# A change to a kernel

A Trainium2 kernel in raw Bass. Each change is traced through the code before it is run; then its result is given, and at the end why.

## The inputs

From the reference program:

~~~python
D_MODEL = 2048
BATCH = 1
SEQ = 256
DEPTH = 1
DEC_BATCH = 8
DEC_SEQ = 4
PAST_LEN = 2048
PAGE_SIZE = 128
HG_HEADS = 16
HG_DK = 128
HG_DV = 128
HG_CHUNK = 32
GDN_QK_HEADS = 16
GDN_V_HEADS = 32
GDN_DK = 128
GDN_DV = 128
GDN_CHUNK = 64
CONV_W = 4
D_FF = 4 * D_MODEL
NORM_EPS = 1e-6
HG_W = HG_HEADS * HG_DK
HG_VW = HG_HEADS * HG_DV
GDN_QK_W = GDN_QK_HEADS * GDN_DK
GDN_V_W = GDN_V_HEADS * GDN_DV
CONV_CH = 2 * GDN_QK_W + GDN_V_W
GDN_SCALE = GDN_DK ** -0.5
IN_SPLITS = (HG_W, HG_W, HG_VW, HG_VW, GDN_QK_W, GDN_QK_W, GDN_V_W, GDN_V_W, GDN_V_HEADS, GDN_V_HEADS, D_MODEL, D_MODEL)
N_IN = 4 * HG_W + 2 * GDN_QK_W + 2 * GDN_V_W + 2 * GDN_V_HEADS + 2 * D_MODEL
kernel_name = "hybrid_hgrn2_gdn_decoder_step"
_drawn_inputs = setup_inputs
def setup_inputs(seed: int = 0) -> dict:
    key = jax.random.key(seed)
    ks = jax.random.split(key, 24)
    f32 = jnp.float32
    def nrm(k, shape, scale):
        return jax.random.normal(k, shape, f32) * scale
    dt = jnp.exp(jax.random.uniform(ks[14], (DEPTH, GDN_V_HEADS), f32, math.log(1e-3), math.log(1e-1)))
    return {
        "x_prompt": nrm(ks[0], (BATCH, SEQ, D_MODEL), 1.0),
        "x_sample": nrm(ks[1], (DEC_BATCH, DEC_SEQ, D_MODEL), 1.0),
        "state_hgrn": nrm(ks[2], (DEPTH, DEC_BATCH, HG_HEADS, HG_DK, HG_DV), 0.5),
        "state_gdn": nrm(ks[3], (DEPTH, DEC_BATCH, GDN_V_HEADS, GDN_DK, GDN_DV), 0.1),
        "cache_conv": nrm(ks[4], (DEPTH, DEC_BATCH, CONV_W - 1, CONV_CH), 1.0),
        "c_prompt": nrm(ks[5], (BATCH, D_MODEL), 1.0),
        "c_sample": nrm(ks[6], (DEC_BATCH, D_MODEL), 1.0),
        "lb_logits": nrm(ks[7], (DEPTH + 1, HG_W), 0.1),
        "w_ada": nrm(ks[8], (DEPTH, D_MODEL, 6 * D_MODEL), 0.5 * D_MODEL ** -0.5),
        "b_ada": nrm(ks[9], (DEPTH, 6 * D_MODEL), 0.02),
        "norm_g": 1.0 + nrm(ks[10], (DEPTH, 4, D_MODEL), 0.02),
        "w_in": nrm(ks[11], (DEPTH, D_MODEL, N_IN), D_MODEL ** -0.5),
        "conv_w": nrm(ks[12], (DEPTH, CONV_W, CONV_CH), CONV_W ** -0.5),
        "A_log": jnp.log(jax.random.uniform(ks[13], (DEPTH, GDN_V_HEADS), f32, 1.0, 16.0)),
        "dt_bias": dt + jnp.log(-jnp.expm1(-dt)),
        "hg_norm_g": 1.0 + nrm(ks[15], (DEPTH, HG_DV), 0.02),
        "gdn_norm_g": 1.0 + nrm(ks[16], (DEPTH, GDN_DV), 0.02),
        "w_out_hg": nrm(ks[17], (DEPTH, HG_VW, D_MODEL), HG_VW ** -0.5),
        "w_out_gdn": nrm(ks[18], (DEPTH, GDN_V_W, D_MODEL), GDN_V_W ** -0.5),
        "w_o": nrm(ks[19], (DEPTH, D_MODEL, D_MODEL), D_MODEL ** -0.5),
        "w_up": nrm(ks[20], (DEPTH, D_MODEL, D_FF), D_MODEL ** -0.5),
        "w_down": nrm(ks[21], (DEPTH, D_FF, D_MODEL), D_FF ** -0.5),
    }
def setup_inputs(seed=0):
    import zlib
    import numpy as np
    out = dict(_drawn_inputs(seed))
    spreads = {}
    factors = {}
    for name, (base, spread) in spreads.items():
        noise = np.random.default_rng([zlib.crc32(name.encode()), seed]).standard_normal(out[name].shape)
        drawn = base * np.exp(spread * noise) if base else spread * noise
        out[name] = jnp.asarray(drawn.astype(out[name].dtype))
    for name, factor in factors.items():
        out[name] = (out[name] * factor).astype(out[name].dtype)
    return out
~~~

## The kernel

This version passes the check below. Parts that the changes do not touch are left out, as marked.

~~~python
from contextlib import ExitStack
import concourse.bass as bass
from concourse import mybir
F32 = mybir.dt.float32
F32R = mybir.dt.float32r
ALU = mybir.AluOpType
ACT = mybir.ActivationFunctionType
TABLE_SET = "natural_log_exp_and_others"
P = 128
RAW = 8
SPLIT = 4
PK = 4
AHEAD = 3
EPS = 1e-6
SIGNALS = (
# ... lines 16 to 18 left out
    "chunk_exp tab_made "
    "hi_made lo_made piece_used acc_free0 acc_free1 "
    "h_qexp h_qden h_qrec h_sc h_fden h_frec h_f h_k h_ln h_scan h_diff h_e h_decayed h_decayed_p "
# ... lines 22 to 28 stand in the diff
    "t_den t_out t_stored0 t_stored1 t_in0 t_in1 t_s2 t_s3 m_hi m_lo w_sum w_ss w_ln w_rs w_h w_hsq "
    "w_xin0 w_xin1 w_clear w_t2 w_xturned b_lo b_hi y_turned y_out y_stored"
).split()
COUNTS_ON = {
    "g_d": "h_turned", "g_kk": "h_ds", "g_l1": "h_ss", "g_uts": "h_o", "g_ss": "h_qexp", "g_ssln": "h_ln",
    "g_rs": "h_gexp", "g_qkt": "h_tok", "g_qpt": "h_sq", "g_ex": "h_ssln", "g_wcp": "h_rs", "g_ocp": "h_e",
    "g_cw": "h_qden", "g_part": "h_qrec", "g_cden": "h_gden", "g_crec": "h_grec", "g_zden": "h_fden",
    "g_zrec": "h_frec", "g_sc": "h_sc", "g_tokv": "h_f", "g_tokqk": "h_k", "g_a": "h_scan", "g_qkm": "h_diff",
    "g_u1": "h_decayed", "g_oadd": "h_at", "g_ot1": "h_t1", "g_out": "h_out", "g_gr": "h_spread",
    "g_tokd": "h_decayed_p", "g_vt": "h_olo", "f_hi": "m_hi", "f_lo": "m_lo", "w_t1": "t_s3", "b_tmp": "t_s2",
    "f_sq": "b_lo",
}
EARLIER = 16
def atleast0(count):
    return max(count, 0) if isinstance(count, int) else count
class At:
# ... lines 45 to 49 left out
    def slot(self, k, ring):
# ... lines 51 to 57 left out
def hybrid_layer(nc, x_prompt, x_sample, state_hgrn, state_gdn, cache_conv, c_prompt, c_sample, lb_logits,
# ... lines 59 to 61 left out
    TP, D = x_prompt.shape[1:]
    NB, TS = x_sample.shape[:2]
    NS = NB * TS
    T = TP + NS
# ... lines 66 to 69 left out
    HC, GC = 32, 64
# ... lines 71 to 112 left out
    with ExitStack() as ctx:
        def scoped(stack):
            def sb(name, shape, dt=F32):
                return stack.enter_context(nc.sbuf_tensor(name, shape, dt))
            return sb
        sb = scoped(ctx)
        sg = {n: ctx.enter_context(nc.semaphore(n)) for n in SIGNALS}
# ... lines 120 to 144 left out
        with ExitStack() as front:
# ... lines 146 to 150 left out
            with ExitStack() as part:
# ... lines 152 to 167 left out
                gxs = sb("gxs", [NS, NB, GH])
                bgs = sb("bgs", [P, 576])
            with ExitStack() as part:
# ... lines 171 to 173 left out
                hsq, hrs, ht1, hof = (sb(f"h_{n}", [P, T]) for n in ("sq", "rs", "t1", "of"))
                hD = sb("h_D", [P, 2, T])
# ... lines 176 to 185 stand in the diff
                hsc = sb("h_sc", [P, 2])
        UW = 3 + TP + NB * (3 + TS)
        CW = UW - 3
        with ExitStack() as part:
# ... lines 190 to 197 left out
            gtq = sb("g_tq", [P, 3, P])
            gtk = sb("g_tk", [P, 3, P])
            gbv = sb("g_bv", [P, 3, 2, P])
            gbek = sb("g_bek", [P, 3, 2, P])
            gkl = sb("g_kl", [P, 3, 2, P])
            gqp = sb("g_qp", [P, 3, 2, P])
            gvn = gqp
            gqT = sb("g_qT", [P, T])
            gkT = sb("g_kT", [P, T])
            gqpT = sb("g_qpT", [P, 2, TP])
# ... lines 208 to 223 left out
            gQW = sb("g_QW", [P, 2, NB, 2, TS])
# ... lines 225 to 231 stand in the diff
            gn1 = sb("g_n1", [P, 2, T])
# ... lines 233 to 235 left out
            gsc = sb("g_sc", [P, 2, 27])
# ... lines 237 to 254 left out
        acc = [ctx.enter_context(nc.psum_tensor(f"acc{i}", [P, 512], F32)) for i in range(2)]
        R = {b: ctx.enter_context(nc.psum_tensor(f"bank{b}", [P, 512], F32)) for b in range(2, 8)}
# ... lines 257 to 272 left out
        def _(sp):
# ... lines 274 to 292 left out
            def slab(at, k, weights, row, col):
                for h in range(2):
# ... lines 295 to 302 left out
                    sp.dma_start(raw[:, s:s + 2].rearrange("p a k c -> p (a k) c"),
                                 weights[:, bass.ds(k0, 8) if not isinstance(k0, int) else slice(k0, k0 + 8),
                                         bass.ds(col, P)]).then_inc(raw_in[s // 2], 16)
# ... lines 306 to 347 left out
            def store_y(n):
                for k in range(2):
                    sp.wait_ge(sg["y_out"], 2 * n + k + 1)
                    col = bass.ds(n * (2 * P) + k * P, P)
                    sp.dma_start(y_prompt[0].rearrange("(a p) d -> p a d", p=P)[:, :, col], ytok[:, k, 0:2, :]).then_inc(sg["y_stored"], 16)
                    sp.dma_start(y_sample.rearrange("b t d -> (b t) d")[:, col], ytok[0:NS, k, 2, :]).then_inc(sg["y_stored"], 16)
# ... lines 354 to 359 left out
            sp.wait_ge(sg["g_tail_stored"], 96 * GJ)
        M_WA, M_WB1, M_GB, M_WB2 = KT, 2 * KT, 3 * KT, 4 * KT
        @block.tensor
        def _(pe):
# ... lines 364 to 399 left out
            for j in range(KT):
# ... lines 401 to 404 left out
                turn(bank[:, TP:T], xs[:, j * P:(j + 1) * P], ident[0:NS, 0:NS]).then_inc(sg["x_turned"], 1)
# ... lines 406 to 423 left out
            for a in range(3):
                rows_ = P if a < 2 else NS
# ... lines 426 to 436 left out
            def hgrn_steps(s, n):
                if s == 0:
# ... lines 439 to 445 left out
                    turn(R[3][0:NS, 0:P], hX[:, 3, TP:T], ident[:, :])
                    turn(R[3][0:NS, P:2 * P], hi_[:, TP:T], ident[:, :])
                    for a in range(2):
                        mm(R[4][:, a * P:(a + 1) * P], hX[:, 1, a * P:(a + 1) * P], hX[:, 0, a * P:(a + 1) * P], start=True, stop=True)
                    mm(R[4][0:NS, TP:T], hX[:, 1, TP:T], hX[:, 0, TP:T], start=True, stop=True).then_inc(sg["h_turned"], 1)
                if s == 8:
                    pe.wait_ge(sg["h_tok"], n + 1)
# ... lines 453 to 456 left out
                    for a in range(2):
                        last = mm(R[2 + a][:, :], htoks[:, 0, :], hiXs[:, 4 * a:4 * a + 4, :].rearrange("p c v -> p (c v)"),
                                  start=True, stop=True)
                    last.then_inc(sg["h_ds"], 1)
                if s == 15:
# ... lines 462 to 464 left out
                    pe.wait_ge(sg["h_t1"], n)
# ... lines 466 to 472 stand in the diff
                    for b in range(NB):
                        last = mm(R[7][:, TP + b * TS:TP + (b + 1) * TS], hS0[:, b, :], hX[:, 2, TP + b * TS:TP + (b + 1) * TS],
                                  start=False, stop=(b == NB - 1), skip_group_check=True)
# ... lines 476 to 496 left out
            def delta_first(s, j):
# ... lines 498 to 503 left out
                if s == 42:
# ... lines 505 to 513 left out
                    last.then_inc(sg["g_turned"], 1)
                    for k in range(4):
                        last = turn(R[6][0:27, k * P:(k + 1) * P], gtail[:, k, :], ident[:, :])
# ... lines 517 to 523 stand in the diff
                    for bank, src in ((R[7], lambda a: gtq[:, a]), (R[4], lambda a: gtk[:, a]),
                                      (R[6], lambda a: gqp[:, a, 0]), (R[5], lambda a: gqp[:, a, 1])):
                        for a in range(2):
                            turn(bank[:, a * P:(a + 1) * P], src(a), ident[:, :])
                        last = turn(bank[:, TP:T], src(2)[0:NS], ident[0:NS, 0:NS])
                    last.then_inc(sg["g_qk_turned"], 1)
# ... lines 530 to 538 left out
            def delta_second(s, n, halos):
                if s == 2:
# ... lines 541 to 547 left out
                    mm(R[5][0:NS, 160:192], gkT[:, TP:T], gqT[:, TP:T], start=True, stop=True).then_inc(sg["g_kk"], 1)
# ... lines 549 to 568 left out
                if s in (8, 12, 16, 20, 24):
# ... lines 570 to 582 left out
                        for e in range(2):
                            last = mm(R[4][0:NS, e * NS:(e + 1) * NS], gTs[:, e, :], gPUs[:, e, :], start=True, stop=True)
# ... lines 585 to 590 stand in the diff
                    for e in range(2):
                        last = mm(R[7][:, 64 + e * NS:64 + (e + 1) * NS], gbv[0:NS, 2, e, :], gUs[:, e, :], start=True, stop=True)
                    last.then_inc(sg["g_uts"], 1)
                if s == 13:
                    pe.wait_ge(sg["g_qw"], n + 1)
                    pe.wait_ge(sg["g_s0"], 32 * (n + 1))
                    for e in range(2):
                        for b in range(NB):
# ... lines 599 to 606 left out
                if s in (19, 25):
                    e = (s - 19) // 6
                    pe.wait_ge(sg["g_vx"], 2 * n + e + 1)
                    pe.wait_ge(sg["g_qws"], n + 1)
# ... lines 611 to 617 stand in the diff
                    pe.wait_ge(sg["g_unew"], 5 * n + 5)
                    pe.wait_ge(sg["g_tnew"], 4 * n + 4)
                    for p in range(4):
                        mm(R[3][:, p * P:(p + 1) * P], gbek[:, p // 2, p % 2, :], gUi[:, p, :], start=True, stop=True)
                    for p in range(4):
                        bank = (R[2], R[6])[p // 2]
                        last = mm(bank[:, (p % 2) * P:(p % 2 + 1) * P], gUi[:, p, :], gbv[:, p // 2, p % 2, :], start=(p % 2 == 0),
                                  stop=False, skip_group_check=True)
                    last.then_inc(sg["g_w"], 1)
                if s in (29, 33, 37, 40):
# ... lines 628 to 631 left out
                    a, r0, col = c // 2, GC * (c % 2), 2 * P * (c % 2)
                    for e in range(2):
                        last = mm(R[5][:, col + e * P:col + (e + 1) * P], gkl[r0:r0 + GC, a, e, :], gvn[r0:r0 + GC, a, e, :],
                                  start=True, stop=True, skip_group_check=True)
                    last.then_inc(sg["g_ds"], 1)
# ... lines 637 to 646 left out
                if s == 41:
# ... lines 648 to 658 left out
                    last.then_inc(sg["g_o"], 1)
# ... lines 660 to 697 left out
            def token_turn(n):
                for k in range(2):
# ... lines 700 to 703 left out
                    turn(R[3 + k][:, TP:T], xrow[0:NS, k, 2, :], ident[0:NS, 0:NS]).then_inc(sg["w_xturned"], 1)
# ... lines 705 to 718 left out
            def result_turn(n):
                for k in range(2):
# ... lines 721 to 724 left out
                    turn(R[3 + k][0:NS, 2 * P:3 * P], tu[:, k, TP:T], ident[:, :]).then_inc(sg["y_turned"], 1)
# ... lines 726 to 730 left out
        def _(act):
# ... lines 732 to 735 left out
            f(ce[:, 0, 16:16 + P], R[3][:, P:2 * P], ACT.Exp, scale=-1.0).then_inc(sg["c_exp"], 1)
# ... lines 737 to 745 left out
            f(xss[:, 1, :], xss[:, 0, :], ACT.Ln, scale=1.0 / D, bias=eps[:, :]).then_inc(sg["pro_act"], 1)
            act.wait_ge(sg["pro_act"], 4)
            f(xss[:, 2, :], xss[:, 1, :], ACT.Exp, scale=-0.5).then_inc(sg["x_rs"], 1)
            def ada(n):
                for k in range(2):
# ... lines 751 to 753 left out
                    f(modrow[:, k, :], acc[k][0:NC, :], ACT.Copy).then_inc(sg["ada_rows"], 1)
            repeat(act, ada, ADA_BLOCKS // 2)
            for j in range(KT):
                act.wait_ge(sg["a_tmp"], j + 1)
                f(ahi[:, j, :], atmp[:, j % 2, :], ACT.Copy).then_inc(sg["a_hi"], 1)
            def split_hi(at, k):
                k += AHEAD
                s, r = at.slot(k, SPLIT), at.slot(k, RAW)
                act.wait_ge(raw_in[r // 2], ADA_LOADS + at.loads_done(k))
                act.wait_ge(sg["piece_used"], atleast0(at.pieces_before(k) - SPLIT + 1))
                f(whi[:, s], raw[:, r], ACT.Copy).then_inc(sg["hi_made"], 1)
# ... lines 765 to 773 left out
            f(bg[0:GH, 1, :], acc[0][0:GH, 0:T], ACT.Exp, scale=-1.0).then_inc(sg["beta_exp"], 1)
# ... lines 775 to 785 left out
            def hgrn_own(at, s, i):
                if s == 8:
                    slab_done(at, 0)
                    act.wait_ge(sg["h_gden"], i)
                    f(he[:, :], acc[at.bank(0)][:, 0:T], ACT.Exp, scale=-1.0).then_inc(sg["h_qexp"], 1)
                if s == 16:
                    slab_done(at, 1)
                    act.wait_ge(sg["h_qden"], i + 1)
                    f(he[:, :], acc[at.bank(1)][:, 0:T], ACT.Exp,
                      scale=-1.0).then_inc(sg[f"acc_free{at.bank(1)}"], 1)
# ... lines 796 to 798 left out
                if s == 22:
# ... lines 800 to 804 left out
                    f(hE[:, 1, :], hD[:, 0, :], ACT.Exp, scale=-1.0)
                    f(hE[:, 2, :], hG[:, :], ACT.Exp)
                    f(hE[:, 3, :], hD[:, 1, :], ACT.Exp).then_inc(sg["h_e"], 1)
                if s == 24:
                    slab_done(at, 2)
                    act.wait_ge(sg["h_turned"], i)
                    f(hi_[:, :], acc[at.bank(2)][:, 0:T], ACT.Copy).then_inc(sg[f"acc_free{at.bank(2)}"], 1)
                if s == 32:
                    slab_done(at, 3)
                    act.wait_ge(sg["h_fden"], i + 1)
                    f(he[:, :], acc[at.bank(3)][:, 0:T], ACT.Exp, scale=-1.0).then_inc(sg["h_gexp"], 1)
            def hgrn_prev(s, n):
                if s == 1:
# ... lines 818 to 824 stand in the diff
                    f(hsq[:, :], R[7][:, 0:T], ACT.Square).then_inc(sg["h_sq"], 1)
                if s == 20:
                    act.wait_ge(sg["h_ss"], n + 1)
                    act.wait_ge(sg["h_t1"], n)
                    f(hse[:, :], R[4][:, 0:T], ACT.Ln, scale=1.0 / P, bias=eps[:, :]).then_inc(sg["h_ssln"], 1)
                    act.wait_ge(sg["h_ssln"], n + 1)
                    f(hrs[:, :], hse[:, :], ACT.Exp, scale=-0.5).then_inc(sg["h_rs"], 1)
                if s == 23:
                    act.wait_ge(sg["h_out"], n + 1)
                    f(ohi[:, n, :] if isinstance(n, int) else ohi[:, bass.ds(n, 1), :].squeeze(1), hof[:, :], ACT.Copy).then_inc(sg["h_ohi"], 1)
            def hgrn(at, i, n):
                for s in range(33):
                    if s % 2 == 0 and s < 32:
                        split_hi(at, s // 2)
                    if n is not None:
# ... lines 840 to 843 left out
            def gate(at, k, g):
                slab_done(at, k)
                act.wait_ge(sg["t_out"], atleast0(g - 1))
                f(pa[:, k % 2, :], acc[at.bank(k)][:, 0:T], ACT.Exp,
                  scale=-1.0).then_inc(sg[f"acc_free{at.bank(k)}"], 1)
# ... lines 849 to 865 left out
            def delta_own(at, s, j):
                if s in (8, 16, 24, 32):
                    k = s // 8 - 1
                    slab_done(at, k)
                    act.wait_ge(sg["g_tail"], j)
                    src = acc[at.bank(k)]
                    f(gU[:, k, 3:3 + TP], src[:, 0:TP], ACT.Copy)
                    f(sample_of(gU[:, k, :], TS)[:, :, 3:], src[:, TP:T].rearrange("p (b t) -> p b t", t=TS),
                      ACT.Copy).then_inc(sg[f"acc_free{at.bank(k)}"], 1)
                if s in (12, 20, 28, 36):
                    k = (s - 12) // 8
                    act.wait_ge(sg["g_tap"], 4 * j + k + 1)
                    act.wait_ge(sg["g_z"], 2 * j)
                    act.wait_ge(sg["g_c"], 4 * j + k)
                    f(gce[:, 0:CW], gca[:, 0:CW], ACT.Exp, scale=-1.0).then_inc(sg["g_cexp"], 1)
                if s == 43:
                    act.wait_ge(sg["g_turned"], j + 1)
                    for a in range(3):
                        m = P if a < 2 else NS
                        for k in range(2):
                            last = f(gjunk[0:m, :], (R[2], R[3], R[5])[a][0:m, k * P:(k + 1) * P], ACT.Square,
                                     accum_out=gss[0:m, 0, a, k:k + 1]).then_inc(sg["g_ss"], 1)
                            act.wait_ge(sg["g_ss"], EARLIER + 6 * j + 2 * a + k + 1)
                    f(gss[:, 1], gss[:, 0], ACT.Ln, bias=eps[:, :]).then_inc(sg["g_ssln"], 1)
                    act.wait_ge(sg["g_ssln"], EARLIER + j + 1)
                    f(gss[:, 2], gss[:, 1], ACT.Exp, scale=-0.5).then_inc(sg["g_rs"], 1)
# ... lines 892 to 897 stand in the diff
                    f(gkT[:, :], R[4][:, 0:T], ACT.Copy).then_inc(sg["g_qkt"], 1)
                    for e in range(2):
                        bank = (R[6], R[5])[e]
                        f(gqpT[:, e, :], bank[:, 0:TP], ACT.Copy)
                        last = f(gQW[:, e, :, 0, :], bank[:, TP:T].rearrange("p (b t) -> p b t", t=TS), ACT.Copy)
                    last.then_inc(sg["g_qpt"], 1)
                if s in (47, 48):
                    k = s - 47
                    slab_done(at, 4 + k)
                    act.wait_ge(sg["g_c"], 4 * j + 4)
                    act.wait_ge(sg["g_z"], 2 * j + k)
                    f(gce[:, 0:T], acc[at.bank(4 + k)][:, 0:T], ACT.Exp, scale=-1.0).then_inc(sg["g_zexp"], 1)
            def delta_prev(s, n, slot):
# ... lines 911 to 915 left out
                if s in (7, 11, 15, 19, 23):
                    l = (s - 3) // 4
                    act.wait_ge(sg["g_pu"], 5 * n + l)
                    last = f(gPU[:, :, :], R[3][:, :].rearrange("p (q s) -> p q s", s=P), ACT.Copy)
# ... lines 920 to 922 left out
                if s == 12:
                    act.wait_ge(sg["g_uts"], EARLIER + n + 1)
                    f(gQW[:, :, :, 1, :], R[7][:, 0:2 * NS].rearrange("p (e b t) -> p e b t", e=2, t=TS), ACT.Copy,
                      scale=-1.0).then_inc(sg["g_qw"], 1)
                if s == 14:
                    act.wait_ge(sg["g_sw"], n + 1)
                    act.wait_ge(sg["g_oadd"], EARLIER + n)
                    f(gqws[:, :].rearrange("p e b k t -> p (e b k t)"), R[4][:, 0:128], ACT.Copy).then_inc(sg["g_qws"], 1)
                if s == 18:
                    act.wait_ge(sg["g_vtt"], n + 1)
                    f(gvns[:, :, :], R[5][0:NS, 0:2 * P].rearrange("p (e v) -> p e v", v=P), ACT.Copy).then_inc(sg["g_vns"], 1)
                if s == 28:
                    act.wait_ge(sg["g_w"], n + 1)
                    f(gPU[:, :, :], R[3][:, :].rearrange("p (q s) -> p q s", s=P), ACT.Copy, scale=-1.0).then_inc(sg["g_wcp"], 1)
                if s in (28, 32, 36, 39):
# ... lines 938 to 940 left out
                    f(gvn[r0:r0 + GC, a], (R[2], R[6])[a][r0:r0 + GC, 0:2 * P].rearrange("p (e v) -> p e v", v=P),
                      ACT.Copy).then_inc(sg["g_vn"], 1)
                if s == 42:
                    act.wait_ge(sg["g_o"], n + 1)
                    act.wait_ge(sg["g_out"], EARLIER + n)
                    for e in range(2):
                        last = f(go[:, e, 0:TP], (R[7], R[4])[e][:, 0:TP], ACT.Copy)
# ... lines 948 to 950 left out
                if s == 44:
                    act.wait_ge(sg["g_oss"], n + 1)
                    act.wait_ge(sg["g_olo"], n)
                    for e in range(2):
                        f(gn2[:, e, :], (R[7], R[4])[e][:, 0:T], ACT.Ln, scale=1.0 / P, bias=eps[:, :]).then_inc(sg["g_ossln"], 1)
                    act.wait_ge(sg["g_ossln"], 2 * n + 2)
                    f(gn1[:, :, :], gn2[:, :, :], ACT.Exp, scale=-0.5).then_inc(sg["g_ors"], 1)
                if s == 47:
                    act.wait_ge(sg["g_out"], EARLIER + n + 1)
                    f(ohi[:, bass.ds(2 * slot, 2), :] if not isinstance(slot, int) else ohi[:, 2 * slot:2 * slot + 2, :],
# ... lines 961 to 971 stand in the diff
            def first_half(at, n):
                for k in range(2):
# ... lines 974 to 976 left out
                    f(pb[:, k, :], acc[at.bank(k)][:, 0:T], ACT.Copy).then_inc(sg[f"acc_free{at.bank(k)}"], 1)
            loop(act, first_half, S_WB1, 2, KT // 2)
            loop(act, lambda at, n: delta(at, n + 1 + HALF, n + HALF, n), S_G2, 6, GJ - 1 - HALF)
            for s in range(49):
                if s % 2 == 0 and s < 48:
                    split_hi(At(S_GB0), s // 2)
                delta_prev(s, GJ - 1, HALF - 1)
# ... lines 984 to 986 left out
            def both(at, n):
                for k in range(2):
                    slab_hi(at, k)
                    act.wait_ge(sg["t_s3"], 2 * n + k + 1)
                    f(mhi[:, bass.ds(2 * n + k, 1), :].squeeze(1), tt[:, k, :], ACT.Copy).then_inc(sg["m_hi"], 1)
# ... lines 992 to 1002 left out
            def norm(v):
                act.wait_ge(sg["w_ss"], v)
                act.wait_ge(sg["w_t1"], EARLIER + KT * (v - 1))
                f(tsum2[:, :], R[2][:, 0:T], ACT.Ln, scale=1.0 / D, bias=eps[:, :]).then_inc(sg["w_ln"], 1)
                act.wait_ge(sg["w_ln"], v)
                f(trs[:, :], tsum2[:, :], ACT.Exp, scale=-0.5).then_inc(sg["w_rs"], 1)
# ... lines 1009 to 1016 left out
            with act.Fori(0, KT // 2) as n:
                for k in range(2):
                    act.wait_ge(sg["b_tmp"], EARLIER + 2 * n + k + 1)
                    f(block_of(ahi, n, k), tu[:, k, :], ACT.Copy).then_inc(sg["b_hi"], 1)
            with act.Fori(0, FG) as g:
                with act.Fori(0, KT // 2) as n:
                    at = At(S_FF, n + g * KT, 2)
                    for k in range(2):
# ... lines 1025 to 1029 left out
                        f(block_of(ohi, n, k), tu[:, k, :], ACT.Copy).then_inc(sg["f_hi"], 1)
# ... lines 1031 to 1042 left out
            def result_out(n):
                for k in range(2):
# ... lines 1045 to 1047 left out
                    f(ytok[0:NS, k, 2, :], R[3 + k][0:NS, TP:TP + P], ACT.Copy).then_inc(sg["y_out"], 1)
            repeat(act, result_out, KT // 2)
        @block.vector
        def _(dve):
# ... lines 1052 to 1084 left out
            def ada(n):
                for k in range(2):
                    c = 2 * n + k
                    dve.wait_ge(sg["ada_turned"], c + 1)
                    tt_(mod[:, bass.ds(4 * c, 4), :], R[6 + k][:, 0:4 * NC].rearrange("p (q v) -> p q v", v=NC),
                        vec[:, 1, bass.ds(4 * c, 4)].unsqueeze(2).to_broadcast([P, 4, NC]), ADD).then_inc(sg["ada_free"], 1)
# ... lines 1091 to 1097 left out
            def modulate(out, src, scale, shift, inner, last):
# ... lines 1099 to 1101 left out
                tt_(so, ss_, scale(1), MUL).then_inc(sg[inner[0]], 1)
# ... lines 1103 to 1113 left out
            def split_lo(at, k):
                k += AHEAD
                s, r = at.slot(k, SPLIT), at.slot(k, RAW)
                dve.wait_ge(sg["hi_made"], at.pieces_before(k) + 1)
                dve.wait_ge(sg["piece_used"], atleast0(at.pieces_before(k) - SPLIT + 1))
                tt_(wlo[:, s], raw[:, r], whi[:, s].bitcast(F32), SUB).then_inc(sg["lo_made"], 1)
# ... lines 1120 to 1146 left out
            for b in range(NB):
# ... lines 1148 to 1150 left out
            for a in range(3):
# ... lines 1152 to 1155 left out
                copy(tab[0:m, :, 12 + a], bgT[0:m, a, GH:2 * GH])
                for k in range(2):
# ... lines 1158 to 1163 stand in the diff
                return (p_[:, :, kp:kp + 1].to_broadcast([P, NHC, HC]), s_[:, :, ks:ks + 1].to_broadcast([P, NB, TS]))
            def by_chunk(ap):
                return ap[:, 0:TP].rearrange("p (c t) -> p c t", t=HC), ap[:, TP:T].rearrange("p (b t) -> p b t", t=TS)
# ... lines 1167 to 1207 left out
            def hgrn_prev(at, s, n):
                if s == 1:
# ... lines 1210 to 1213 left out
                    tt_(hAT[0:NS, TP:T], R[4][0:NS, TP:T], smask[:, :], MUL).then_inc(sg["h_at"], 1)
# ... lines 1215 to 1258 left out
            for s in range(33):
                if s % 2 == 0 and s < 32:
                    split_lo(At(S_GA0), s // 2)
# ... lines 1262 to 1279 left out
            drained(At(S_WA, KT // 2 - 1, 2), 0)
            drained(At(S_WA, KT // 2 - 1, 2), 1)
# ... lines 1282 to 1287 stand in the diff
            def delta_own(at, s, j):
                if s == 0:
                    for k, (first, mul, size) in enumerate(((0, 1, 1), (GJ, 1, 1), (2 * GJ, 2, 2))):
                        src = taps[:, :, first + j * mul:first + j * mul + size] if isinstance(j, int) else \
                            taps[:, :, bass.ds(first + j * mul, size)]
                        last = copy(gcw[:, k:k + size, :].rearrange("p b a -> p a b"), src)
                    last.then_inc(sg["g_cw"], 1)
                    dve.wait_ge(sg["g_halo_turned"], j + 1)
                    copy(sample_of(gU[:, :, :], 0)[:, :, :, 0:3], R[7][:, 0:96].rearrange("p (c b s) -> p c b s", c=4, b=NB)
# ... lines 1297 to 1310 left out
                if s in (13, 21, 29, 37):
# ... lines 1312 to 1318 left out
                    dve.wait_ge(sg["g_turned"], j)
# ... lines 1320 to 1327 left out
                if s == 41:
                    dve.wait_ge(sg["g_sdec"], 2 * j)
                    dve.wait_ge(sg["g_st"], 4 * j)
                    dve.wait_ge(sg["g_tokd"], EARLIER + j)
                    copy(gsc[:, :, :], head(tab, 2 * j, 2)).then_inc(sg["g_sc"], 1)
                if s == 44:
                    dve.wait_ge(sg["g_rs"], EARLIER + j + 1)
                    dve.wait_ge(sg["g_sc"], EARLIER + j + 1)
                    dve.wait_ge(sg["g_qk_turned"], j)
# ... lines 1337 to 1340 left out
                    last.then_inc(sg["g_tokqk"], 1)
# ... lines 1342 to 1359 left out
            def delta_prev(s, n, slot):
# ... lines 1361 to 1402 left out
                if s in (30, 34, 38, 41):
                    c = {30: 0, 34: 1, 38: 2, 41: 3}[s]
                    dve.wait_ge(sg["g_ds"], 4 * n + c + 1)
                    dve.wait_ge(sg["g_o"], n)
                    dve.wait_ge(sg["g_stored"], 16 * n)
                    dve.wait_ge(sg["g_st"], 4 * n + c)
                    for e in range(2):
# ... lines 1410 to 1412 left out
                        else:
                            last = stt(gS[:, c, e, :], gS[:, c - 1, e, :], gsc[:, e, 15 + c:16 + c], add, MUL, ADD)
                    last.then_inc(sg["g_st"], 1)
                if s == 42:
                    dve.wait_ge(sg["g_ocp"], EARLIER + n + 1)
                    for e in range(2):
                        last = tt_(go[:, e, TP:T].rearrange("p (b t) -> p b t", t=TS),
                                   (R[7], R[4])[e][:, TP:T].rearrange("p (b t) -> p b t", t=TS), gqws[:, e, :, 0, :], ADD)
                    last.then_inc(sg["g_oadd"], 1)
                if s == 46:
# ... lines 1423 to 1428 left out
                    tt_(gn2[:, :, :], go[:, :, :], gz[:, :, :], MUL).then_inc(sg["g_out"], 1)
                    dve.wait_ge(sg["g_ohi"], n + 1)
# ... lines 1431 to 1446 stand in the diff
            loop(dve, lambda at, n: delta(at, n + 1, n, n), S_G1, 6, HALF, apart=1)
            def only_lo(at, n):
# ... lines 1449 to 1452 left out
            for s in range(49):
                if s % 2 == 0 and s < 48:
                    split_lo(At(S_GB0), s // 2)
                delta_prev(s, GJ - 1, HALF - 1)
# ... lines 1457 to 1493 left out
            def residual(n):
                for k in range(2):
# ... lines 1496 to 1505 left out
                    tt_(us, us, g1[:, 1:NC].unsqueeze(2).to_broadcast([P, NB, TS]), MUL).then_inc(sg["w_t2"], 1)
# ... lines 1507 to 1559 left out
            def result_rows(n):
                for k in range(2):
# ... lines 1562 to 1570 left out
                    tt_(is_, is_, g2_[:, 1:NC].unsqueeze(2).to_broadcast([P, NB, TS]), MUL).then_inc(sg["w_t2"], 1)
# ... lines 1572 to 1575 left out
        def _(pool):
            pt, ps = nc.gpsimd.tensor_tensor, nc.gpsimd.tensor_scalar
# ... lines 1578 to 1625 left out
            def spread(n):
                pool.wait_ge(sg["h_tok"], n + 1)
                pool.wait_ge(sg["h_ds"], n)
# ... lines 1629 to 1635 stand in the diff
                pool.wait_ge(sg["h_k"], i + 1)
                pool.wait_ge(sg["h_o"], i)
                pt(hX[:, 2, :], hq[:, :], hE[:, 2, :], MUL)
                pt(hX[:, 3, :], hk[:, :], hE[:, 3, :], MUL).then_inc(sg["h_decayed_p"], 1)
            def store(n):
                pool.wait_ge(sg["h_new"], 8 * (n + 1))
                out = hg_prompt[0, 0].rearrange("h d v -> d h v")
                out = out[:, n, :] if isinstance(n, int) else out[:, bass.ds(n, 1), :].squeeze(1)
# ... lines 1644 to 1650 stand in the diff
                spread(n)
                store(n)
# ... lines 1653 to 1695 left out
            def store_tail(j, and_state=False):
# ... lines 1697 to 1699 left out
                for c in range(3):
                    pool.dma_start(conv_cols(conv_prompt[0, 0], j, c), gto[0:3, places[c], :]).then_inc(sg["g_tail_stored"], 16)
                    pool.dma_start(conv_cols(conv_sample[0].rearrange("b s c -> (b s) c"), j, c), gto[3:27, places[c], :]
                                   ).then_inc(sg["g_tail_stored"], 16)
# ... lines 1704 to 1709 left out
            def own(j):
# ... lines 1711 to 1713 left out
                def g_of(rows_, a):
                    return gsc[0:rows_, :, 12 + a:13 + a].to_broadcast([rows_, 2, rows_])
                for a in range(2):
                    pt(gGR[:, a, 0], m_str[:, :].unsqueeze(1).to_broadcast([P, 2, P]), g_of(P, a), MUL)
                    pt(gGR[:, a, 1], m_incl[:, :].unsqueeze(1).to_broadcast([P, 2, P]), g_of(P, a), MUL)
                pt(gGRs[:, 0], m_str_s[:, :].unsqueeze(1).to_broadcast([NS, 2, NS]), g_of(NS, 2), MUL)
                last = pt(gGRs[:, 1], smask[:, :].unsqueeze(1).to_broadcast([NS, 2, NS]), g_of(NS, 2), MUL)
                last.then_inc(sg["g_gr"], 1)
# ... lines 1722 to 1728 stand in the diff
                                  gsc[0:m, :, col + a:col + a + 1].to_broadcast([m, 2, P]), MUL)
                last.then_inc(sg["g_tokd"], 1)
            def level(n, l):
# ... lines 1732 to 1739 left out
                last = pt(glev[:, l % 2], gA[:, :, :], levm[:, l, :].unsqueeze(1).to_broadcast([P, 4, P]), MUL)
                if l < 2:
                    last = pt(glevs[:, l], gAs[:, :, :], levm[0:NS, l, 0:NS].unsqueeze(1).to_broadcast([NS, 2, NS]), MUL)
                last.then_inc(sg["g_lev"], 1)
            def prev(n, between=None):
# ... lines 1745 to 1747 left out
                pt(gT[:, :, :], ident[:, :].unsqueeze(1).to_broadcast([P, 4, P]), glev[:, 0], SUB)
                pt(gTs[:, :, :], ident[0:NS, 0:NS].unsqueeze(1).to_broadcast([NS, 2, NS]), glevs[:, 0], SUB).then_inc(sg["g_t1"], 1)
# ... lines 1750 to 1752 left out
                pool.wait_ge(sg["g_o"], n)
                for a in range(2):
                    pt(gat[:, a], gGR[:, a, 1], gQKm[:, a, :].unsqueeze(1).to_broadcast([P, 2, P]), MUL)
                pt(gats[:, :, :], gGRs[:, 1], gQKms[:, :].unsqueeze(1).to_broadcast([NS, 2, NS]), MUL).then_inc(sg["g_attn"], 1)
# ... lines 1757 to 1759 left out
                for e in range(2):
                    pt(gS0[:, e], gS0[:, e], gsc[:, e, 19:27].unsqueeze(2).to_broadcast([P, NB, P]), MUL).then_inc(sg["g_sdec"], 1)
                pool.wait_ge(sg["g_vns"], n + 1)
                for e in range(2):
                    pool.wait_ge(sg["g_dss"], 2 * n + e)
# ... lines 1765 to 1771 stand in the diff
                pool.wait_ge(sg["g_snew"], 2 * n + 2)
                for e in range(2):
                    pool.dma_start(pair_of(gdn_sample, n)[e], gS0[:, e]).then_inc(sg["g_stored_s"], 16)
            def store_prompt(n):
                out = gdn_prompt[0, 0].rearrange("(j e) d v -> j d e v", e=2)
                pool.dma_start(row(out, n), gS[:, NGC - 1]).then_inc(sg["g_stored"], 16)
            pool.wait_ge(sg["g_zero"], 1)
            load_cache(0)
            load_delta(0)
            own(0)
            store_tail(0)
# ... lines 1783 to 1828 left out
            def load_tokens(n):
                pool.wait_ge(sg["w_xturned"], 2 * n)
                for k in range(2):
                    col = bass.ds(n * (2 * P) + k * P, P)
# ... lines 1833 to 1859 left out
~~~

## The check

Each version is built for the chip and then run in the instruction-level simulator with its race detector on. The run must end, and the outputs must be finite and agree with the reference within bounds. A version can fail by a data race, a semaphore race, a deadlock, NaN or inf, wrong values, a read of memory that it has not written, or a refusal by the build. The simulator fills memory that was never written with NaN and refuses most reads of bytes that still belong to an earlier tile.

## Change 1, to the kernel above

~~~diff
--- before.py
+++ after.py
@@ -22,7 +22,7 @@
     "h_gexp h_gden h_grec h_turned h_at h_tok h_spread h_ds h_step h_s0 h_new h_o h_sq h_ss h_ssln h_rs "
     "h_t1 h_out h_ohi h_olo h_stored "
     "g_zero g_cc g_halo_turned g_halo g_tap g_cexp g_c g_tail g_tail_turned g_tail_out "
-    "g_tail_stored g_turned g_qk_turned "
+    "g_tail_stored g_turned g_qp g_qk_turned "
     "g_attn g_lev g_t1 g_pu g_pucp g_ut g_unew g_tnew g_w g_vn g_ds g_st g_ws "
     "g_qw g_sw g_qws g_vtt g_vns g_vx g_dss g_s0 g_sdec g_snew g_o g_osq g_oss g_ossln "
     "g_ors g_ohi g_olo g_zexp g_z g_stored g_stored_s "
@@ -176,10 +176,10 @@
                 hE = sb("h_E", [P, 4, T])
                 hX = sb("h_X", [P, 4, T])
                 htok = sb("h_tok", [P, 4, P])
-                htoks = sb("h_toks", [NS, 2, P])
+                htoks = sb("h_toks", [P, 2, P])
                 hAT = sb("h_AT", [P, T])
                 hiX = sb("h_iX", [P, 2, 4, P])
-                hiXs = sb("h_iXs", [NS, NB, P])
+                hiXs = sb("h_iXs", [P, NB, P])
                 hS = sb("h_S", [P, NHC, P])
                 hS0 = sb("h_S0", [P, NB, P])
                 hSn = sb("h_Sn", [P, NB, P])
@@ -225,7 +225,7 @@
             gqws = sb("g_qws", [P, 2, NB, 2, TS])
             guTs = sb("g_uTs", [P, 2, NS])
             gvns = sb("g_vns", [NS, 2, P])
-            gvX = sb("g_vX", [NS, NB, P])
+            gvX = sb("g_vX", [P, NB, P])
             gS = sb("g_S", [P, 4, 2, P])
             gS0 = sb("g_S0", [P, 2, NB, P])
             go = sb("g_o", [P, 2, T])
@@ -466,7 +466,7 @@
                     for a in range(2):
                         mm(R[7][:, a * P:(a + 1) * P], htok[:, 2 + a, :], hAT[:, a * P:(a + 1) * P], start=(a == 0), stop=False,
                            skip_group_check=True)
-                    mm(R[7][:, TP:T], htoks[:, 1, :], hAT[0:NS, TP:T], start=False, stop=False, skip_group_check=True)
+                    mm(R[7][:, TP:T], htoks[0:NS, 1, :], hAT[0:NS, TP:T], start=False, stop=False, skip_group_check=True)
                     for c in range(1, NHC):
                         mm(R[7][:, c * HC:(c + 1) * HC], hS[:, c - 1, :], hX[:, 2, c * HC:(c + 1) * HC], start=False, stop=False,
                            skip_group_check=True)
@@ -517,7 +517,7 @@
                     last.then_inc(sg["g_tail_turned"], 1)
                 if s == 45:
                     pe.wait_ge(sg["g_tokqk"], EARLIER + j + 1)
-                    pe.wait_ge(sg["g_tokd"], EARLIER + j + 1)
+                    pe.wait_ge(sg["g_qp"], j + 1)
                     pe.wait_ge(sg["g_tokv"], EARLIER + j + 1)
                     pe.wait_ge(sg["g_tail_out"], j + 1)
                     pe.wait_ge(sg["g_ors"], j)
@@ -585,6 +585,7 @@
                     last.then_inc(sg["g_ut"], 1)
                 if s == 11:
                     pe.wait_ge(sg["g_unew"], 5 * n + 1)
+                    pe.wait_ge(sg["g_tokd"], EARLIER + n + 1)
                     pe.wait_ge(sg["g_halo"], halos)
                     for e in range(2):
                         mm(R[7][:, e * NS:(e + 1) * NS], gbek[0:NS, 2, e, :], gUs[:, e, :], start=True, stop=True)
@@ -611,7 +612,7 @@
                     pe.wait_ge(sg["g_vns"], n + 1)
                     pe.wait_ge(sg["g_snew"], 2 * n + e)
                     for a in range(2):
-                        last = mm(R[4 + a][:, :], gkl[0:NS, 2, e, :], gvX[:, 4 * a:4 * a + 4, :].rearrange("p b v -> p (b v)"),
+                        last = mm(R[4 + a][:, :], gkl[:, 2, e, :], gvX[:, 4 * a:4 * a + 4, :].rearrange("p b v -> p (b v)"),
                                   start=True, stop=True)
                     last.then_inc(sg["g_dss"], 1)
                 if s == 27:
@@ -818,7 +819,7 @@
                     act.wait_ge(sg["h_turned"], n + 1)
                     act.wait_ge(sg["h_o"], n)
                     f(htok[:, :, :], R[2][:, :].rearrange("p (a d) -> p a d", d=P), ACT.Copy)
-                    f(htoks[:, :, :], R[3][0:NS, 0:2 * P].rearrange("p (k d) -> p k d", d=P), ACT.Copy).then_inc(sg["h_tok"], 1)
+                    f(htoks[0:NS, :, :], R[3][0:NS, 0:2 * P].rearrange("p (k d) -> p k d", d=P), ACT.Copy).then_inc(sg["h_tok"], 1)
                 if s == 17:
                     act.wait_ge(sg["h_o"], n + 1)
                     act.wait_ge(sg["h_ss"], n)
@@ -892,6 +893,15 @@
                     act.wait_ge(sg["g_tail_turned"], j + 1)
                     act.wait_ge(sg["g_tail_stored"], 96 * j)
                     f(gto[:, :, :], R[6][0:27, :].rearrange("p (k d) -> p k d", d=P), ACT.Copy).then_inc(sg["g_tail_out"], 1)
+                if s == 45:
+                    act.wait_ge(sg["g_tokqk"], EARLIER + j + 1)
+                    act.wait_ge(sg["g_o"], j)
+                    act.wait_ge(sg["g_ds"], 4 * j)
+                    for a in range(3):
+                        m = P if a < 2 else NS
+                        for e in range(2):
+                            last = f(gqp[0:m, a, e, :], gtq[0:m, a, :], ACT.Copy, scale=gsc[0:m, e, 3 + a:4 + a])
+                    last.then_inc(sg["g_qp"], 1)
                 if s == 46:
                     act.wait_ge(sg["g_qk_turned"], j + 1)
                     f(gqT[:, :], R[7][:, 0:T], ACT.Copy)
@@ -961,11 +971,11 @@
                       gn2[:, :, :], ACT.Copy).then_inc(sg["g_ohi"], 1)
             def delta(at, j, n, slot):
                 for s in range(49):
-                    if s % 2 == 0 and s < 48:
-                        split_hi(at, s // 2)
                     if n is not None:
                         delta_prev(s, n, slot)
                     delta_own(at, s, j)
+                    if s % 2 == 0 and s < 48:
+                        split_hi(at, s // 2)
             act.wait_ge(sg["g_zero"], 1)
             delta(At(S_G0), 0, None, None)
             loop(act, lambda at, n: delta(at, n + 1, n, n), S_G1, 6, HALF, apart=1)
@@ -1158,6 +1168,11 @@
                     copy(tab[0:m, :, 3 + 3 * k + a], sums[:, k])
                 step(tt_(tab[0:m, :, 9 + a], bgT[0:m, a, 0:GH], sums[:, 0], MUL))
             copy(tab[:, :, 15:27], bgs[:, 192:576].rearrange("p (c h) -> p h c", h=GH)).then_inc(sg["tab_made"], 1)
+            dve.wait_ge(sg["tab_made"], 1)
+            for rows_ in (slice(NS, 2 * NS), slice(2 * NS, P)):
+                nc.vector.memset(hiXs[rows_, :, :], 0.0)
+                last = nc.vector.memset(htoks[rows_, :, :], 0.0)
+            last.then_inc(sg["tab_made"], 1)
             def at_chunk(ap, which):
                 p_, s_ = ap[:, 0:TP].rearrange("p (c t) -> p c t", t=HC), ap[:, TP:T].rearrange("p (b t) -> p b t", t=TS)
                 kp, ks = (HC // 2, TS // 2) if which == "middle" else (HC - 1, TS - 1)
@@ -1282,6 +1297,9 @@
             dve.wait_ge(sg["h_olo"], HH)
             dve.wait_ge(sg["h_stored"], 32 * HH)
             nc.vector.memset(gU[:, :, 0:3], 0.0)
+            for rows_ in (slice(NS, 2 * NS), slice(2 * NS, P)):
+                nc.vector.memset(gvX[rows_, :, :], 0.0)
+                nc.vector.memset(gkl[rows_, 2, :, :], 0.0)
             nc.vector.memset(gss[:, :, :, :], 1.0).then_inc(sg["g_zero"], 1)
             def head(t, i, size=1):
                 return t[:, i:i + size] if isinstance(i, int) else t[:, bass.ds(i, size)]
@@ -1431,16 +1449,11 @@
                     tt_(head(olo, 2 * slot, 2), gn2[:, :, :], head(ohi, 2 * slot, 2).bitcast(F32), SUB).then_inc(sg["g_olo"], 1)
             def delta(at, j, n, slot):
                 for s in range(49):
-                    if s % 2 == 0 and s < 48:
-                        split_lo(at, s // 2)
-                    if s == 41:
-                        if n is not None:
-                            delta_prev(s, n, slot)
-                        delta_own(at, s, j)
-                        continue
                     if n is not None:
                         delta_prev(s, n, slot)
                     delta_own(at, s, j)
+                    if s % 2 == 0 and s < 48:
+                        split_lo(at, s // 2)
             dve.wait_ge(sg["g_zero"], 1)
             dve.wait_ge(sg["tab_made"], 1)
             delta(At(S_G0), 0, None, None)
@@ -1629,7 +1642,7 @@
                 for a in range(2):
                     pt(hiX[:, a], htok[:, 2 + a, :].unsqueeze(1).to_broadcast([P, P // HC, P]),
                        cm32[:, :].unsqueeze(2).to_broadcast([P, P // HC, P]), MUL)
-                pt(hiXs[:, :, :], htoks[:, 1, :].unsqueeze(1).to_broadcast([NS, NB, P]),
+                pt(hiXs[0:NS, :, :], htoks[0:NS, 1, :].unsqueeze(1).to_broadcast([NS, NB, P]),
                    cm4[:, :].unsqueeze(2).to_broadcast([NS, NB, P]), MUL).then_inc(sg["h_spread"], 1)
             def decayed(i):
                 pool.wait_ge(sg["h_e"], i + 1)
@@ -1644,7 +1657,7 @@
                 pool.dma_start(out, hS[:, NHC - 1, :]).then_inc(sg["h_stored"], 16)
                 pool.dma_start(head_of(hg_sample, n), hSn[:, :, :]).then_inc(sg["h_stored"], 16)
             pool.wait_ge(sg["chunk_exp"], 1)
-            pool.wait_ge(sg["tab_made"], 1)
+            pool.wait_ge(sg["tab_made"], 2)
             load_state(0)
             decayed(0)
             def hgrn(n):
@@ -1722,7 +1735,7 @@
                 pool.wait_ge(sg["g_tokqk"], EARLIER + j + 1)
                 pool.wait_ge(sg["g_o"], j)
                 pool.wait_ge(sg["g_ds"], 4 * j)
-                for out, src, col in ((gqp, gtq, 3), (gbek, gtk, 9), (gkl, gtk, 6)):
+                for out, src, col in ((gbek, gtk, 9), (gkl, gtk, 6)):
                     for a in range(3):
                         m = P if a < 2 else NS
                         last = pt(out[0:m, a], src[0:m, a, :].unsqueeze(1).to_broadcast([m, 2, P]),
@@ -1765,7 +1778,7 @@
                     if e == 1:
                         level(n, 5)
                         pool.wait_ge(sg["g_dss"], 2 * n + 1)
-                    pt(gvX[:, :, :], gvns[:, e, :].unsqueeze(1).to_broadcast([NS, NB, P]),
+                    pt(gvX[0:NS, :, :], gvns[:, e, :].unsqueeze(1).to_broadcast([NS, NB, P]),
                        cm4[:, :].unsqueeze(2).to_broadcast([NS, NB, P]), MUL).then_inc(sg["g_vx"], 1)
                 if between:
                     between()
~~~

### Trace

1. Hunks in order.
 - SIGNALS: new name `g_qp`.
 - `htoks`, `hiXs`, `gvX` grow from NS=32 to 128 partitions.
 - PE s==15: `htoks[0:NS, 1, :]` against `hAT[0:NS, TP:T]`.
 - PE s==45: wait on `g_tokd` becomes a wait on `g_qp`, `j + 1`.
 - PE s==11: new wait `g_tokd`, `EARLIER + n + 1`.
 - PE s in (19, 25): `gkl[:, 2, e, :]`, all 128 rows, against `gvX`.
 - ACT `hgrn_prev`: `htoks[0:NS]` written.
 - ACT s==45: new block of six Copy activations `gtq` to `gqp`, scale from `gsc`.
 - ACT and DVE `delta`: `split_hi`/`split_lo` move behind the delta steps.
 - DVE: memsets of rows 32..63 and 64..127 of `hiXs`, `htoks`, second `tab_made` increment; later memsets of `gvX`, `gkl[rows_, 2]` before `g_zero`.
 - Pool: `hiXs[0:NS]`, `tab_made` wait 2, `gqp` dropped from the product loop, `gvX[0:NS]`.

2. `g_qp` semaphore. It is absent from COUNTS_ON, so it counts from 0, which suits `pe.wait_ge(sg["g_qp"], j + 1)` without EARLIER. Each ACT pass adds 1. The printed names come to about 115, with three lines left out, against the 256 on the core that the Trainium skill's overview gives, of which some are reserved. The builder's own reserve is not visible; a small residual.

3. Space. Row bytes per partition do not change: `hiXs` is 8*128*4 = 4096 B either way, and a tensor with fewer partitions reserves its bytes on all 128. No growth.

4. Are rows 32..127 written before the 128-row matmuls? `mm(R[2 + a][:, :], htoks[:, 0, :], hiXs[:, 4 * a:...])` now contracts 128 rows. ACT writes `htoks[0:NS]`, Pool writes `hiXs[0:NS]`, and the slices 32..63 and 64..127 are zeroed. The added contraction is 0*0. Order: the memsets end with `tab_made` at 2, Pool waits 2 before anything in hgrn, then its spread increments `h_spread`. The PE waits printed at s==8 include `h_tok`; the rest of that list is left out, but PE already needs the spread's `hiXs`. Nothing later writes rows 32..127, so they stay zero for all 16 heads.

5. Do the early memsets land on live bytes? `hiXs` and `htoks` belong to the second `part` scope, which can reuse the addresses of the first, where `bgs` and `gxs` live. The last printed reader of `bgs` is the DVE copy that raises `tab_made`; `dve.wait_ge(sg["tab_made"], 1)` comes before the memsets, so that read has completed. `gxs` feeds the sums behind that table. The intermediate lines of ACT and PE are left out. Pool's old gate for its first hgrn writes, `load_state(0)` among them, was just `chunk_exp` and `tab_made`; the `bgs[:, 192:576]` read sits at the end of the same chain. No printed access contradicts the order.

6. `tab_made` as a semaphore: both increments come from DVE, the second after a wait for the first. A wait for 1 is met by the first increment, Pool's wait for 2 needs both. No ambiguity.

7. `gvX`, `gkl` memsets. They follow the waits `h_olo` HH and `h_stored` 32*HH. The last `h_olo` comes behind `h_ohi`, `h_out`, `h_rs`, `h_ss`, `h_sq`, `h_o`, so PE, ACT and DVE are through with hgrn's last head; Pool's stores are covered by the DMA count. Every delta user starts from `g_zero`. PE's read of the zero rows follows `g_zero`, Pool's `own` (`g_tokd`) and `g_vx`. Pool writes only `out[0:m]` with m=32 for a=2, and the s==29 matmul reads a = c//2 in {0,1}. The zeros survive, and `gvX` rows 32.. are zero too, so the sample state update keeps its value.

8. New ACT block, operands. `scale=gsc[0:m, e, 3 + a:4 + a]` is [m,1], starting at partition 0 like input and output. The Trainium skill's ScalarE text allows scale as a per-partition pointer operand. Columns 3..5 equal the removed tuple's `col` 3 plus a. Product unchanged: gtq times gsc.

9. Ordering of that block. Reads: `gtq` is complete at `g_tokqk` EARLIER+j+1; DVE waits `g_sc` before making it, so `gsc` is ready as well. Writes: `gvn = gqp`, so the old `gvn` must be out of use; ACT waits `g_o` j and `g_ds` 4*j. For j=0 both are 0; for j=5, n=4, four `g_ds` per n give 20 and `g_o` 5; for j=15, 60 and 15. The later `gvn` write at s==28 waits for `g_vn`'s inputs from PE, which is past its s==45 transposes by then.

10. Can DVE overwrite `gsc` while ACT still reads it? At s==41 for j+1, DVE's printed waits are `g_sdec`, `g_st`, `g_tokd`, none of them `g_qp`. But `delta_prev` at s==30 has DVE wait `g_ds` 4n+1 with n=j, raised by PE after its s==45 wait for `g_qp` j+1. So the read is over before the copy. `gtq` is rewritten at s==44, still later, and also after `g_qk_turned` j+1.

11. What did the dropped `g_tokd` wait at s==45 cover? The transposes there read `gtq`, `gtk`, `gqp`, none of Pool's remaining outputs. `gbek` is first read at s==11, where the wait now stands; `gkl` at 19/25 and `gbek` at 27 follow on the same queue. DVE's rewrite of `gtk` at s==44 must follow Pool's reads: `dve.wait_ge(sg["g_tokd"], EARLIER + j)` at s==41 for the new j supplies that. Pool's rewriting of `gbek`/`gkl` keeps `g_o`, `g_ds`.

12. Deadlock from the moved splits? Piece k+3 is made at step 2k, so PE at step s needs the split of step s-6. ACT s==45 needs DVE s==44, which needs ACT s==43 (`g_rs`) and DVE's split of s==42 (ACT's s==42). ACT's split at s==44 makes piece 25 and needs 22 used, pieces 0..21, PE steps through 42 or so. PE then waits at 45 for `g_qp`. No ring.

13. A cycle would also arise if ACT's step s waited for DVE's step s+1 at an even s, since DVE's split now follows ACT's delta. ACT s==12 needs `g_tap`, whose maker is left out; s==20 needs `g_c` of DVE s==13; s==42 needs PE 41; s==46 needs PE 45; s==47 needs DVE 46; s==48 needs a `g_z` from DVE, with no split at 47 or 48. Slab waits: slab 0 at s==8 uses pieces 0..3, made by s==0 of that pass; slab 5 at s==48 uses pieces 20..23, made by s==40. For j=0 the pieces 0..2 are made ahead. The printed lines close no ring.

14. PE at s==11 waits for Pool's `own(n)`, which needs `g_tokqk` n+1, `g_o` n and `g_ds` 4n, all from the previous pass. `own(0)` precedes the Pool loop. No wait on later PE work.

15. Memset start partitions are 32 with 32 rows and 64 with 64 rows, on quadrant edges; DVE has no inputs there. PSUM bank use does not change: R[6] keeps `g_tail_out`, R[4] and R[7] keep `g_ors`.

16. Weighing: no certain fault appears. The riskiest new access is ACT's read of `gsc` and write of `gqp`, closed by the `g_ds` chain in step 10 and the `g_o`/`g_ds` waits in step 9. Second are the early memsets on reused addresses, closed by `dve.wait_ge(sg["tab_made"], 1)` as far as printed. The version is expected to pass.

Verdict before the run: it passes the check (chance of passing: 80 in 100).

### Result

The version passed the check.

## Why change 1 passed

A near version failed with a data race:

~~~text
RaceCondition: Serialization hazard (Pool instruction with Q7 core 0 writing SBUF partitions 32-47 then Pool instruction with Q7 core 2 writing SBUF partitions 32-47): the earlier instruction is Pool instruction #60 and engine Pool is only synchronized with Pool instructions through #58 when the current instruction issues; two Q7 cores both reading, or both writing, the same 16 SBUF partitions at the same time can corrupt data and hang the Pool engine (seen on trn2 hardware). Make the Pool engine wait for the earlier instruction's completion before it issues the current one.
Earlier instruction:
[cut]
~~~

From that version to this one:

~~~diff
--- before.py
+++ after.py
@@ -1169,4 +1169,9 @@
                 step(tt_(tab[0:m, :, 9 + a], bgT[0:m, a, 0:GH], sums[:, 0], MUL))
             copy(tab[:, :, 15:27], bgs[:, 192:576].rearrange("p (c h) -> p h c", h=GH)).then_inc(sg["tab_made"], 1)
+            dve.wait_ge(sg["tab_made"], 1)
+            for rows_ in (slice(NS, 2 * NS), slice(2 * NS, P)):
+                nc.vector.memset(hiXs[rows_, :, :], 0.0)
+                last = nc.vector.memset(htoks[rows_, :, :], 0.0)
+            last.then_inc(sg["tab_made"], 1)
             def at_chunk(ap, which):
                 p_, s_ = ap[:, 0:TP].rearrange("p (c t) -> p c t", t=HC), ap[:, TP:T].rearrange("p (b t) -> p b t", t=TS)
@@ -1293,4 +1298,7 @@
             dve.wait_ge(sg["h_stored"], 32 * HH)
             nc.vector.memset(gU[:, :, 0:3], 0.0)
+            for rows_ in (slice(NS, 2 * NS), slice(2 * NS, P)):
+                nc.vector.memset(gvX[rows_, :, :], 0.0)
+                nc.vector.memset(gkl[rows_, 2, :, :], 0.0)
             nc.vector.memset(gss[:, :, :, :], 1.0).then_inc(sg["g_zero"], 1)
             def head(t, i, size=1):
@@ -1650,8 +1658,5 @@
                 pool.dma_start(head_of(hg_sample, n), hSn[:, :, :]).then_inc(sg["h_stored"], 16)
             pool.wait_ge(sg["chunk_exp"], 1)
-            pool.wait_ge(sg["tab_made"], 1)
-            for rows_ in (slice(NS, 2 * NS), slice(2 * NS, P)):
-                nc.gpsimd.memset(hiXs[rows_, :, :], 0.0)
-                nc.gpsimd.memset(htoks[rows_, :, :], 0.0)
+            pool.wait_ge(sg["tab_made"], 2)
             load_state(0)
             decayed(0)
@@ -1785,7 +1790,4 @@
                 pool.dma_start(row(out, n), gS[:, NGC - 1]).then_inc(sg["g_stored"], 16)
             pool.wait_ge(sg["g_zero"], 1)
-            for rows_ in (slice(NS, 2 * NS), slice(2 * NS, P)):
-                nc.gpsimd.memset(gvX[rows_, :, :], 0.0)
-                nc.gpsimd.memset(gkl[rows_, 2, :, :], 0.0)
             load_cache(0)
             load_delta(0)
~~~

The riskiest place is the clearing of rows 32..127, read by the 128-row matmuls from `hiXs`, `htoks`, `gvX` and `gkl`. DVE clears them, and semaphores carry that to Pool: `pool.wait_ge(sg["tab_made"], 2)` needs the increment after the last early memset, and `pool.wait_ge(sg["g_zero"], 1)` follows the later ones.

The near version did the clearing on Pool with `nc.gpsimd.memset`, over slices starting at 32 and 64. Counted from the operand's start, core 0 owns 32-47 in a start-32 memset, while core 2 owns them in a start-0 instruction of more than 32 rows. Nothing made Pool wait for its own memsets. The message gives that pair: "core 0 writing SBUF partitions 32-47 then Pool instruction with Q7 core 2". The earlier instruction is #60, with Pool synchronized only through #58. Likely it is one of the two early start-32 memsets, the later one a full-width write such as `hX` in `decayed(0)`; the message names no tensor. The two Pool sites are the same pattern; a failure of the second alone is not run.

The deciding rule comes from the message; the Trainium skill's GPSIMD page agrees that consecutive Pool instructions are no barrier between cores. Every printed Pool compute in the passing version starts at partition 0, so each core keeps its partitions.

On a chip. No chip run of this version is shown, and a pass in the simulator leaves that open.

The trace in hindsight. The forecast was right. Steps 4 to 7 decided it: zero rows written by DVE before `tab_made` reaches 2 or `g_zero` reaches 1, and untouched afterwards.

Recounted: 116 printed names, including `g_qp`; piece 25 needs 22 used; `g_ds` 20 and 60 for j=5 and j=15.

Step 9's guard for the `gvn` write at s==28 rests on left-out lines; the printed `act.wait_ge(sg["g_qk_turned"], j + 1)` at s==46 closes it. Step 5's address reuse, step 7's links from `h_sq` to `h_ss`, `h_rs` to `h_out` and `h_ohi` to `h_olo`, and part of step 13 (`g_tap`, `g_c`) lean on left-out lines. The pass settles the deadlock doubts of 12 and 13 in the simulator. No step asked which Q7 core writes which partitions.

To carry over. When padding rows are cleared at a start partition other than 0, check whether Pool does it beside start-0 Pool instructions with no wait on its own completion, since the same partitions then belong to different Q7 cores.
